# A change to a kernel

A Trainium2 kernel in Tile for eight cores. Each change is traced through the code before it is run; then its result is given, and at the end why.

## The inputs

From the reference program:

~~~python
D_MODEL = 1024
BATCH = 1
SEQ = 1024
DEPTH = 1
PLE_DIM = 256
MIX_WIDTH = D_MODEL
ATTN_WIDTH = MIX_WIDTH // 2
SGU_WIDTH = MIX_WIDTH - ATTN_WIDTH
HEAD_DIM = 64
N_ATTN_HEADS = ATTN_WIDTH // HEAD_DIM
N_SGU_GROUPS = 4
SGU_GROUP_DIM = SGU_WIDTH // N_SGU_GROUPS
SGU_CHUNK = 128
DILATION_PAIRS = ((128, 1), (512, 4), (2048, 16))
QBLK = 128
D_FF = ((8 * D_MODEL + 3 * 256 - 1) // (3 * 256)) * 256
PROJ_COLS = 3 * ATTN_WIDTH + 2 * SGU_WIDTH
EPS = 1e-6
NEG = -1e30
kernel_name = "hybrid_dilated_attn_gmlp_block"
_drawn_inputs = setup_float32
def setup_float32(seed: int = 0) -> dict:
    key = jax.random.key(0)
    ks = jax.random.split(key, 20)
    f32 = jnp.float32
    def nrm(k, shape, scale):
        return jax.random.normal(k, shape, f32) * scale
    def gain(k, shape):
        return 1.0 + 0.05 * jax.random.normal(k, shape, f32)
    L = DEPTH
    return {
        "x": jax.random.normal(ks[0], (BATCH, SEQ, D_MODEL), f32),
        "p": jax.random.normal(ks[1], (DEPTH, BATCH, SEQ, PLE_DIM), f32),
        "ln_pre_mix": gain(ks[2], (L, D_MODEL)),
        "w_in": nrm(ks[3], (L, D_MODEL, PROJ_COLS), D_MODEL ** -0.5),
        "sgu_ln_g": gain(ks[4], (L, SGU_GROUP_DIM)),
        "sgu_ln_b": nrm(ks[5], (L, SGU_GROUP_DIM), 0.02),
        "w_spatial": nrm(ks[6], (L, N_SGU_GROUPS, SGU_CHUNK, SGU_CHUNK), SGU_CHUNK ** -0.5),
        "b_spatial": gain(ks[7], (L, N_SGU_GROUPS, SGU_CHUNK)),
        "attn_out_norm": gain(ks[8], (L, ATTN_WIDTH)),
        "sgu_out_norm": gain(ks[9], (L, SGU_WIDTH)),
        "w_out": nrm(ks[10], (L, MIX_WIDTH, D_MODEL), MIX_WIDTH ** -0.5),
        "ln_post_mix": gain(ks[11], (L, D_MODEL)),
        "ln_pre_ffn": gain(ks[12], (L, D_MODEL)),
        "w_gate_up": nrm(ks[13], (L, D_MODEL, 2 * D_FF), D_MODEL ** -0.5),
        "w_down": nrm(ks[14], (L, D_FF, D_MODEL), D_FF ** -0.5),
        "ln_post_ffn": gain(ks[15], (L, D_MODEL)),
        "w_pe_gate": nrm(ks[16], (L, D_MODEL, D_MODEL), D_MODEL ** -0.5),
        "b_pe_gate": nrm(ks[17], (L, D_MODEL), 0.02),
        "w_pe_proj": nrm(ks[18], (L, PLE_DIM, D_MODEL), PLE_DIM ** -0.5),
    }
def setup_float32(seed=0):
    import zlib
    import numpy as np
    out = dict(_drawn_inputs(seed))
    spreads = {}
    factors = {'sgu_ln_g': 15.116, 'sgu_ln_b': 30.38, 'b_pe_gate': 29.152, 'b_spatial': 4.555}
    for name, (base, spread) in spreads.items():
        noise = np.random.default_rng([zlib.crc32(name.encode()), seed]).standard_normal(out[name].shape)
        drawn = base * np.exp(spread * noise) if base else spread * noise
        out[name] = __import__('jax').numpy.asarray(drawn.astype(out[name].dtype))
    for name, factor in factors.items():
        out[name] = (out[name] * factor).astype(out[name].dtype)
    return out
def setup_inputs():
    return {k: jnp.asarray(v).astype(jnp.bfloat16) for k, v in setup_float32(0).items()}
~~~

## The kernel

This version passes the check below.

~~~python
import numpy as np
import ml_dtypes
from concourse import mybir, bass
from concourse.replica_groups import (
    CoreAddress,
    get_cc_xor_peer_info,
    get_dma_mask_from_physical,
    logical_to_physical_core_id,
)
ACT = mybir.ActivationFunctionType
ALU = mybir.AluOpType
AX = mybir.AxisListType
ENG = mybir.EngineType
BF = mybir.dt.bfloat16
F32 = mybir.dt.float32
NEG = -1e30
EPS = 1e-6
def input_shard_spec():
    rows = ("core_a", "core_b", "hbm")
    return {"x": (None, rows, None), "p": (None, None, rows, None)}
def _mult(d):
    m = ((d >= 0) & (d <= 128)).astype(np.float64)
    m += (d >= 0) & (d <= 512) & (d % 4 == 0)
    m += (d >= 0) & (d % 16 == 0)
    return m
def _tables():
    bf = ml_dtypes.bfloat16
    rnd = lambda v: float(np.float32(v).astype(bf))
    best = None
    for i in range(128):
        c = 1.0 + i / 128.0
        err = max(abs(c * rnd(np.log(v) / c) - np.log(v)) for v in (2.0, 3.0))
        if best is None or err < best[0]:
            best = (err, c)
    c = best[1]
    p = np.arange(128)[:, None]
    q = np.arange(128)[None, :]
    negt = np.zeros((128, 8, 128))
    negm = np.zeros((128, 8, 128))
    for dl in range(8):
        m = _mult(128 * dl + q - p)
        negt[:, dl] = np.where(m > 0, np.log(np.maximum(m, 1)) / c, NEG)
        negm[:, 7 - dl] = np.where(_mult(128 * dl + p - q) > 0, 0.0, NEG)
    ctab = np.concatenate([np.eye(128), c * np.eye(128), negm.reshape(128, -1), negt.reshape(128, -1)], 1)
    j = np.arange(1024)
    ka = np.zeros((8, 3, 1024))
    for h in range(8):
        s = 2.0 ** -(h + 1)
        ka[h, 0] = 1.0
        ka[h, 1] = s * (j // 128 * 128)
        ka[h, 2] = s * (j % 128)
    return ctab.astype(np.float32).astype(bf), ka.astype(np.float32).astype(bf)
def kernel(tc, ins, outs):
    nc = tc.nc
    out = outs[0]
    ctab_np, ka_np = _tables()
    ctab_d = nc.inline_tensor(ctab_np, name="ctab_c")
    ka_d = nc.inline_tensor(ka_np, name="ka_c")
    last = []
    gate = []
    marks = {}
    def sync(a, b):
        tc.add_manual_dep(
            a.ins, b.ins.name,
            mybir.DependencyInfo(mybir.DependencyClass.Sync, mybir.DependencyReason.DATA),
            reason="pace",
        )
    def wload(o, i, depth=3):
        d = nc.sync.dma_start(out=o, in_=i)
        if depth and len(last) >= depth:
            sync(d, last[-depth])
        while gate:
            sync(d, gate.pop())
        last.append(d)
        return d
    with (
        tc.sbuf_pool(name="w", bufs=1) as W,
        tc.sbuf_pool(name="s", bufs=2) as S,
        tc.psum_pool(name="ps", bufs=4) as PP,
        tc.psum_pool(name="ps2", bufs=2) as PP2,
    ):
        def psum(dt=F32):
            return PP.tile([128, 512 if dt == F32 else 1024], dt, tag="ps", name="ps")
        def psum2():
            return PP2.tile([128, 1024], F32, tag="ps2", name="ps2")
        T = lambda shape, dt, name, **k: W.tile(shape, dt, name=name, **k)
        x_own = T([128, 1024], BF, "x_own")
        ctab = T([128, 2304], BF, "ctab")
        ident, identc = ctab[:, 0:128], ctab[:, 128:256]
        negm, negt = ctab[:, 256:1280], ctab[:, 1280:2304]
        gn1 = T([8, 128], BF, "gn1")
        gn2 = T([128, 256], BF, "gn2", tag="gn2x")[0:32, 0:128]
        gT = T([128, 32], F32, "gT")
        rowv = T([1, 3328], BF, "rowv")
        zt = T([128, 512], BF, "zt")
        ones1 = T([1, 128], BF, "ones1")
        neghalf = T([128, 8], F32, "neghalf")
        xnT = T([128, 8, 128], BF, "xnT")
        wqk = [T([128, 4, 1024], BF, "wqk0", tag="wA"), T([128, 4, 1024], BF, "wqk1")]
        wv = T([128, 8, 512], BF, "wv")
        w_uz = T([128, 8, 1024], BF, "w_uz", tag="wD")
        w_o = T([128, 8, 1024], BF, "w_o", tag="wC")
        wgu = T([128, 8, 2, 1408], BF, "wgu")
        wd = T([128, 11, 1024], BF, "wd")
        p_sb = T([128, 256], BF, "p_sb")
        ws_n = T([128, 4, 128], BF, "ws_n")
        gpm = T([128, 1024], BF, "gpm")
        gpf = T([128, 1024], BF, "gpf")
        lgb = T([128, 256], BF, "lgb")
        q_s = T([64, 8, 128], BF, "q_s", tag="mg")
        k_s = T([64, 8, 128], BF, "k_s", tag="m")
        Qr = T([128, 8, 128], BF, "Qr")
        Kr = T([128, 8, 128], BF, "Kr")
        v_s = T([128, 8, 65], BF, "v_s")
        v_r = T([128, 8, 65], BF, "v_r")
        a2a_in = T([128, 8, 64], BF, "a2a_in")
        a2a_out = T([128, 8, 64], BF, "a2a_out")
        fT = T([128, 2, 8, 128], BF, "fT")
        yrecv = T([128, 1024], BF, "yrecv")
        gat = [t[:].rearrange("p k n -> p (k n)").rearrange("p (c r n) -> p c r n", c=2, r=8)[:, c]
               for t in (wqk[1], wv) for c in range(2)]
        wi = ins["w_in"][0].rearrange("(k p) n -> p k n", p=128)
        warm = S.tile([128, 8], F32, name="warm", bufs=1)
        nc.vector.memset(zt[:], 0.0)
        nc.vector.memset(neghalf[:], -0.5)
        nc.scalar.dma_start(out=ctab[:, 0:256], in_=ctab_d[:, 0:256])
        wload(x_own[:], ins["x"][0], 0)
        nc.sync.dma_start(out=gn1[:], in_=ins["ln_pre_mix"][0].rearrange("(k p) -> k p", p=128))
        for k in range(4):
            wload(wqk[0][:, k, :], wi[:, k, 0:1024], 0)
        nc.vector.memset(ones1[:], 1.0)
        nc.vector.memset(Qr[64:96, :, :], 1.0)
        nc.vector.memset(Qr[64:65, :, :], 0.0)
        nc.vector.memset(v_s[:, :, 64:65], 1.0)
        nc.vector.memset(gn2, 0.0)
        nc.scalar.activation(warm[:], neghalf[:], ACT.Exp)
        with tc.collective(
            replica_groups=[list(range(8))],
            shared_outs=[Qr[0:64], Kr[0:64], v_r[:], a2a_out[:], fT[:], yrecv[:], wqk[1][:], wv[:]],
            sems=9,
        ) as cc, tc.manual_schedule(engines={ENG.PE, ENG.Activation, ENG.DVE, ENG.SP}):
            sem = cc.sems
            D = nc.sync.dma_start
            for k in range(4, 8):
                wload(wqk[k // 4][:, k % 4, :], wi[:, k, 0:1024], 0)
            D(out=rowv[:, 0:1024], in_=ins["ln_post_mix"][0:1, :])
            D(out=rowv[:, 1024:2048], in_=ins["ln_post_ffn"][0:1, :])
            D(out=rowv[:, 2048:2176], in_=ins["sgu_ln_g"][0:1, :])
            D(out=rowv[:, 2176:2304], in_=ins["sgu_ln_b"][0:1, :])
            pid = nc.sync.partition_id()
            par = pid % 2
            D(out=Kr[64:67, :, :], in_=ka_d[bass.ds(pid, 1), :, :].rearrange("a b (r c) -> (a b) r c", r=8))
            wload(negm, ctab_d[:, 256:1280], 0)
            def rms(ss, n, w=1):
                t = S.tile([128, w], F32, name="rt")
                if len(ss) == 1:
                    nc.gpsimd.tensor_scalar(t[:], ss[0], n * EPS, None, op0=ALU.add)
                else:
                    nc.gpsimd.tensor_scalar(t[:], ss[0], ss[1], n * EPS, op0=ALU.add, op1=ALU.add)
                r = S.tile([128, w], F32, name="rr", bufs=8)
                nc.gpsimd.tensor_tensor(r[:], t[:], neghalf[:, 0:w], op=ALU.pow)
                return r
            def tiny(name):
                return S.tile([128, 1], F32, name=name, bufs=2)
            def sq_act(src, acc):
                junk = S.tile([128, 512], BF, name="junk_a", bufs=2)
                return nc.scalar.activation(junk[:, 0:src.shape[-1]], src, ACT.Square, accum_out=acc)
            def dot_dve(a, b, acc, scale=1.0, init=0.0):
                junk = S.tile([128, 512], BF, name="junk_d", bufs=1)
                return nc.vector.tensor_tensor_reduce(junk[:, 0:a.shape[-1]], a, b, scale, init, ALU.mult, ALU.add, acc)
            def transposes(src, nk, dst=None):
                pt = psum(BF) if dst is None else dst
                for k in range(nk):
                    nc.tensor.transpose(pt[:, k * 128:(k + 1) * 128], src[:, k * 128:(k + 1) * 128], ident)
                return pt
            def evac_dve(dst, pt, k0, k1, gcol=None):
                v = pt[:, k0 * 128:k1 * 128].rearrange("p (k i) -> p k i", i=128)
                if gcol is None:
                    return nc.vector.tensor_copy(dst[:, k0:k1], v)
                g = gT[:, gcol + k0:gcol + k1].unsqueeze(2).to_broadcast([128, k1 - k0, 128])
                return nc.vector.tensor_tensor(dst[:, k0:k1], v, g, op=ALU.mult)
            def evac_act(dst, pt, k0, k1, gcol=None):
                if gcol is None:
                    return nc.scalar.copy(dst[:, k0:k1], pt[:, k0 * 128:k1 * 128].rearrange("p (k i) -> p k i", i=128))
                for k in range(k0, k1):
                    i = nc.scalar.activation(dst[:, k], pt[:, k * 128:(k + 1) * 128], ACT.Copy,
                                             scale=gT[:, gcol + k:gcol + k + 1])
                return i
            def clear(pt):
                nc.tensor.matmul(pt[:, 0:512], lhsT=zt[0:1, 0:128], rhs=zt[0:1, :], start=True, stop=False,
                                 skip_group_check=True)
            def dummy(pt, n):
                for _ in range(n):
                    nc.tensor.matmul(pt[:, 0:512], lhsT=zt[:, 0:128], rhs=zt[:], start=True, stop=True)
            pt0 = psum()
            dummy(pt0, 6)
            ssx = [tiny("ssx0"), tiny("ssx1")]
            dot_dve(x_own[:, 0:512], x_own[:, 0:512], ssx[0][:])
            sq_act(x_own[:, 512:1024], ssx[1][:])
            r_x = rms([ssx[0][:], ssx[1][:]], 1024)
            ssx_e = T([128, 1], F32, "ssx_e")
            nc.gpsimd.tensor_scalar(ssx_e[:], ssx[0][:], ssx[1][:], 1024 * EPS, op0=ALU.add, op1=ALU.add)
            pg = psum(BF)
            nc.tensor.transpose(pg[:, 0:8], gn1[:], ident[0:8, 0:8])
            nc.vector.tensor_scalar(gT[:, 0:8], pg[:, 0:8], 32.0, None, op0=ALU.mult)
            dummy(pt0, 2)
            xn = T([128, 1024], BF, "xn", tag="xn")
            pts = []
            for n in range(2):
                sl = slice(n * 512, (n + 1) * 512)
                nc.vector.tensor_scalar(xn[:, sl], x_own[:, sl], r_x[:], None, op0=ALU.mult)
                pts.append(transposes(xn[:, sl], 4))
            evac_dve(xnT[:, 0:4], pts[0], 0, 4, 0)
            evac_act(xnT[:, 4:8], pts[1], 0, 4, 4)
            pq = [psum(), psum()]
            for t in range(2):
                clear(pq[t])
            for k in range(8):
                for a in range(8):
                    nc.tensor.matmul(pq[a // 4][:, (a % 4) * 128:(a % 4 + 1) * 128],
                                     lhsT=wqk[k // 4][:, k % 4, a * 128:(a + 1) * 128], rhs=xnT[:, k, :],
                                     start=False, stop=(k == 7), skip_group_check=True)
            q_v = q_s[:].rearrange("p (a o) i -> p a o i", o=2)
            k_v = k_s[:].rearrange("p (a o) i -> p a o i", o=2)
            for o in range(2):
                ps_ = slice(64 * o, 64 * o + 64)
                evq = nc.scalar.activation(q_v[:, :, o, :], pq[0][ps_, :].rearrange("p (a i) -> p a i", a=4),
                                           ACT.Copy, scale=0.125)
                evk = nc.vector.tensor_copy(k_v[:, :, o, :], pq[1][ps_, :].rearrange("p (a i) -> p a i", a=4))
            n_a = 0
            for d, sr in ((Qr, q_s), (Kr, k_s)):
                n_a += cc.remote_dma_broadcast_einops(d[0:64], sr[:], remote_sem=sem[0], rearrange="R p S f -> S p R f")
            cc.wait_inc(sem[0], n_a, acquire=[Qr[0:64], Kr[0:64]])
            wload(w_uz[:, 0:4, 512:1024], wi[:, 0:4, 2048:2560])
            gate.extend([evq, evk])
            wload(w_uz[:, 4:8, 512:1024], wi[:, 4:8, 2048:2560])
            wload(negt, ctab_d[:, 1280:2304])
            D(out=rowv[:, 2304:3328], in_=ins["b_pe_gate"][0:1, :])
            D(out=gn2[0:8, :], in_=ins["ln_pre_ffn"][0].rearrange("(k p) -> k p", p=128))
            D(out=gn2[8:12, :], in_=ins["attn_out_norm"][0].rearrange("(k p) -> k p", p=128))
            D(out=gn2[12:16, :], in_=ins["sgu_out_norm"][0].rearrange("(k p) -> k p", p=128))
            D(out=gn2[16:20, :], in_=ins["b_spatial"][0])
            for n in range(2):
                wload(wv[:, 4 * n:4 * n + 4, :], wi[:, 4 * n:4 * n + 4, 1024:1536])
            wload(ws_n[:], ins["w_spatial"][0].rearrange("g i j -> i g j"))
            wload(w_uz[:, 0:4, 0:512], wi[:, 0:4, 1536:2048])
            wload(p_sb[:], ins["p"][0, 0])
            marks["wu1"] = wload(w_uz[:, 4:8, 0:512], wi[:, 4:8, 1536:2048])
            wout = ins["w_out"][0].rearrange("(k p) n -> p k n", p=128)
            for n in range(2):
                for kk in (1, 0):
                    d = wload(w_o[:, 4 * kk:4 * kk + 4, n * 512:(n + 1) * 512],
                              wout[:, 4 * kk:4 * kk + 4, n * 512:(n + 1) * 512])
                    marks[f"wo{n}{kk}"] = d
            late = T([128, 7424], BF, "late", tag="wD")
            ysend = late[:, 6400:7424]
            wpp = late[:, 0:2048].rearrange("p (k n) -> p k n", k=2)
            wload(wpp, ins["w_pe_proj"][0].rearrange("(k p) n -> p k n", p=128))
            gsrc = ins["w_gate_up"][0].rearrange("(k p) n -> p k n", p=128)
            dsrc = ins["w_down"][0]
            def load_gu(t0, t1):
                for j in range(2):
                    wload(wgu[:, :, j, t0 * 128:t1 * 128],
                          gsrc[:, :, bass.ds(par * 1408 + 2816 * j + t0 * 128, (t1 - t0) * 128)])
                    marks[f"gu{t0}{j}"] = last[-1]
            def load_wd(t0, t1):
                wload(wd[:, t0:t1, :],
                      dsrc[bass.ds(par * 1408 + t0 * 128, (t1 - t0) * 128), :].rearrange("(t p) n -> p t n", p=128))
            for t0 in range(0, 11, 2):
                t1 = min(t0 + 2, 11)
                load_gu(t0, t1)
                load_wd(t0, t1)
            wpg = T([128, 8, 1024], BF, "wpg", tag="wC")
            pgs = ins["w_pe_gate"][0].rearrange("(k p) n -> p k n", p=128)
            for n in range(4):
                wload(wpg[:, 2 * n:2 * n + 2, :], pgs[:, 2 * n:2 * n + 2, :])
            mx = T([128, 8], F32, "mx")
            mxb = T([128, 8], BF, "mxb")
            GR = [(0, 4), (4, 6), (6, 8)]
            PS = {}
            def s_mm(i):
                pS = PS[i] = psum2()
                w = (i + 1) * 128
                for lo in range(0, w, 512):
                    hi = min(lo + 512, w)
                    nc.tensor.matmul(pS[:, lo:hi], lhsT=Qr[0:67, i, :], rhs=Kr[0:67, lo // 128:hi // 128, :],
                                     start=True, stop=True)
            def s_red(i):
                w = (i + 1) * 128
                junk = S.tile([128, 1024], BF, name="junk_m", bufs=2)
                nc.vector.tensor_tensor_reduce(junk[:, 0:w], PS[i][:, 0:w], negm[:, (7 - i) * 128:1024], 1.0, NEG,
                                               ALU.add, ALU.max, mx[:, i:i + 1])
            def neg_max(g):
                a, b = GR[g]
                nc.vector.tensor_scalar(mxb[:, a:b], mx[:, a:b], -1.0, None, op0=ALU.mult)
            def put_max(g):
                a, b = GR[g]
                pm = psum(BF)
                for i in range(a, b):
                    nc.tensor.transpose(pm[0:1, (i - a) * 128:(i - a + 1) * 128], mxb[:, i:i + 1], ident)
                nc.scalar.copy(Qr[64:65, a:b, :], pm[0:1, 0:(b - a) * 128].rearrange("p (b i) -> p b i", i=128))
            E = {}
            def st_pass(g):
                a, b = GR[g]
                bank, used, part = None, 0, []
                def flush():
                    nonlocal bank
                    if bank is None:
                        return
                    e = T([128, used], BF, f"e{g}_{part[0][0]}")
                    nc.scalar.activation(e[:], bank[:, 0:used], ACT.Exp)
                    for j, q0, off in part:
                        E[g, j] = (e, q0, off)
                    bank = None
                for j in range(b):
                    q0 = max(j, a)
                    n = (b - q0) * 128
                    if bank is not None and used + n > 512:
                        flush()
                    if bank is None:
                        bank, used, part = psum(), 0, []
                    o = bank[:, used:used + n]
                    nc.tensor.matmul(o, lhsT=Kr[0:67, j, :], rhs=Qr[0:67, q0:b, :], start=True, stop=False)
                    nc.tensor.matmul(o, lhsT=identc, rhs=negt[:, (q0 - j) * 128:(b - j) * 128], start=False, stop=True)
                    part.append((j, q0, used))
                    used += n
                flush()
            def pv_pass(g):
                a, b = GR[g]
                po = psum()
                for i in range(a, b):
                    for j in range(i + 1):
                        e, q0, off = E[g, j]
                        s = off + (i - q0) * 128
                        nc.tensor.matmul(po[:, (i - a) * 65:(i - a + 1) * 65], lhsT=e[:, s:s + 128], rhs=v_r[:, j, :],
                                         start=(j == 0), stop=(j == i))
                pov = po[:, 0:(b - a) * 65].rearrange("p (i d) -> p i d", d=65)
                rd = S.tile([128, 4, 1], F32, name="rd")
                nc.vector.reciprocal(rd[:, 0:b - a], pov[:, :, 64:65])
                marks["pv"] = nc.vector.tensor_tensor(a2a_in[:, a:b, :], pov[:, :, 0:64],
                                        rd[:, 0:b - a].to_broadcast([128, b - a, 64]), op=ALU.mult)
            uz = T([128, 1024], BF, "uz", tag="uz")
            u, z = uz[:, 0:512], uz[:, 512:1024]
            def uz_half(n, pu, k0=0, k1=8):
                for k in range(k0, k1):
                    nc.tensor.matmul(pu[:], lhsT=xnT[:, k, :], rhs=w_uz[:, k, n * 512:(n + 1) * 512],
                                     start=(k == 0), stop=(k == 7))
            def uz_gelu(n, pu):
                nc.scalar.activation(uz[:, n * 512:(n + 1) * 512], pu[:], ACT.Gelu_apprx_tanh)
            def v_part():
                pv = psum()
                for k in range(8):
                    nc.tensor.matmul(pv[:], lhsT=xnT[:, k, :], rhs=wv[:, k, :], start=(k == 0), stop=(k == 7))
                evv = nc.scalar.copy(v_s[:, :, 0:64], pv[:].rearrange("p (h d) -> p h d", h=8))
                n_v = cc.remote_dma_broadcast_einops(v_r[:], v_s[:], remote_sem=sem[1], rearrange="R p S f -> S p R f")
                cc.wait_inc(sem[1], n_v, acquire=[v_r[:]])
                sync(marks["wu1"], evv)
            def bcast(dst, c0, n, scale):
                for lo in range(0, n, 512):
                    w = min(512, n - lo)
                    pb = psum()
                    nc.tensor.matmul(pb[:, 0:w], lhsT=ones1[:], rhs=rowv[:, c0 + lo:c0 + lo + w], start=True, stop=True)
                    nc.scalar.activation(dst[:, lo:lo + w], pb[:, 0:w], ACT.Copy, scale=scale)
            pz = psum()
            bcast(gpm, 0, 1024, 32.0)
            bcast(lgb, 2048, 256, 1.0)
            bcast(gpf, 1024, 1024, 32.0)
            dummy(pz, 2)
            nc.scalar.activation(warm[:], neghalf[:], ACT.Gelu_apprx_tanh)
            dummy(pz, 3)
            for i in range(3):
                s_mm(i)
                s_red(i)
            s_mm(3)
            s_red(3)
            neg_max(0)
            s_mm(4)
            s_red(4)
            uz_half(1, pz, 0, 4)
            s_mm(5)
            s_red(5)
            neg_max(1)
            put_max(0)
            s_mm(6)
            s_red(6)
            uz_half(1, pz, 4, 8)
            uz_gelu(1, pz)
            s_mm(7)
            s_red(7)
            neg_max(2)
            put_max(1)
            pg2 = psum(BF)
            nc.tensor.transpose(pg2[:, 0:32], gn2, ident[0:32, 0:32])
            nc.vector.tensor_scalar(gT[:, 8:16], pg2[:, 0:8], 32.0, None, op0=ALU.mult)
            nc.vector.tensor_scalar(gT[:, 16:24], pg2[:, 8:16], 512.0 ** 0.5, None, op0=ALU.mult)
            nc.vector.tensor_copy(gT[:, 24:28], pg2[:, 16:20])
            st_pass(0)
            mv = T([128, 4, 2], F32, "mv")
            for g in range(4):
                st = S.tile([128, 6], F32, name="st")
                nc.vector.bn_stats(st[:], z[:, g * 128:(g + 1) * 128])
                nc.vector.bn_aggr(mv[:, g, :], st[:])
            r_z = rms([mv[:, :, 1]], 1, 4)
            wsm = T([128, 4, 128], BF, "wsm", tag="sgt")
            nc.gpsimd.affine_select(wsm[:], ws_n[:], pattern=[[0, 4], [-1, 128]], compare_op=ALU.is_ge, fill=0.0,
                                    base=0, channel_multiplier=1)
            zn = T([128, 4, 128], BF, "zn")
            for g in range(4):
                nc.vector.tensor_scalar(zn[:, g, :], z[:, g * 128:(g + 1) * 128], mv[:, g, 0:1], r_z[:, g:g + 1],
                                        op0=ALU.subtract, op1=ALU.mult)
            nc.vector.tensor_tensor(zn[:], zn[:], lgb[:, 0:128].unsqueeze(1).to_broadcast([128, 4, 128]), op=ALU.mult)
            nc.vector.tensor_tensor(zn[:], zn[:], lgb[:, 128:256].unsqueeze(1).to_broadcast([128, 4, 128]), op=ALU.add)
            v_part()
            put_max(2)
            st_pass(1)
            wsT = T([128, 4, 128], BF, "wsT")
            evac_dve(wsT, transposes(wsm[:].rearrange("p g j -> p (g j)"), 4), 0, 4)
            st_pass(2)
            pmx = psum()
            for g in range(4):
                nc.tensor.matmul(pmx[:, g * 128:(g + 1) * 128], lhsT=wsT[:, g, :], rhs=zn[:, g, :], start=True, stop=True)
            mixb = T([128, 4, 128], BF, "mixb", tag="xn")
            nc.vector.tensor_tensor(mixb[:], pmx[:].rearrange("p (g c) -> p g c", g=4),
                                    gT[:, 24:28].unsqueeze(2).to_broadcast([128, 4, 128]), op=ALU.add)
            pv_pass(0)
            pv_pass(1)
            pv_pass(2)
            n_o = cc.remote_dma_broadcast_einops(a2a_out[:], a2a_in[:], remote_sem=sem[2], rearrange="R p S f -> S p R f")
            cc.wait_inc(sem[2], n_o, acquire=[a2a_out[:]])
            sync(marks["wo10"], marks["pv"])
            pu0 = psum()
            uz_half(0, pu0)
            pTt = T([128, 2, 128], BF, "pTt", tag="gn2x")
            ptp = transposes(p_sb, 2)
            nc.vector.tensor_copy(pTt[:], ptp[:, 0:256].rearrange("p (k i) -> p k i", k=2))
            pd = psum()
            dummy(pd, 5)
            uz_gelu(0, pu0)
            sg = T([128, 512], BF, "sg", tag="sgt")
            nc.vector.tensor_tensor(sg[:], mixb[:].rearrange("p g c -> p (g c)"), u, op=ALU.mult)
            ss_s = tiny("ss_s")
            sq_act(sg[:], ss_s[:])
            r_s = rms([ss_s[:]], 512)
            sT = T([128, 4, 128], BF, "sT")
            evac_dve(sT, transposes(sg, 4), 0, 4, 20)
            ag = a2a_out[:].rearrange("p r f -> p (r f)")
            aT = T([128, 4, 128], BF, "aT")
            evac_dve(aT, transposes(ag, 4), 0, 4, 16)
            ss_a = tiny("ss_a")
            sq_act(ag, ss_a[:])
            r_a = rms([ss_a[:]], 512)
            t_s = T([128, 1024], F32, "t_s", tag="ts")
            for n in range(2):
                p2 = psum()
                for k in range(4):
                    nc.tensor.matmul(p2[:], lhsT=sT[:, k, :], rhs=w_o[:, 4 + k, n * 512:(n + 1) * 512],
                                     start=(k == 0), stop=(k == 3))
                nc.scalar.activation(t_s[:, n * 512:(n + 1) * 512], p2[:], ACT.Copy, scale=r_s[:])
            m = T([128, 1024], BF, "m", tag="m")
            mg = T([128, 1024], BF, "mg", tag="mg")
            h = T([128, 1024], F32, "h")
            hb = T([128, 1024], BF, "hb", tag="uz")
            f = T([128, 1024], BF, "f", tag="xn")
            ssm = [tiny("ssm0"), tiny("ssm1")]
            bb = [0.0, tiny("bb0")[:], tiny("bb1")[:]]
            cg = [tiny("cg0"), tiny("cg1")]
            for n in range(2):
                sl = slice(n * 512, (n + 1) * 512)
                p1 = psum()
                for k in range(4):
                    nc.tensor.matmul(p1[:], lhsT=aT[:, k, :], rhs=w_o[:, k, sl], start=(k == 0), stop=(k == 3))
                nc.vector.scalar_tensor_tensor(m[:, sl], p1[:], r_a[:], t_s[:, sl], op0=ALU.mult, op1=ALU.add)
                sq_act(m[:, sl], ssm[n][:])
                nc.vector.tensor_tensor(mg[:, sl], m[:, sl], gpm[:, sl], op=ALU.mult)
                sq_act(mg[:, sl], cg[n][:])
            for n in range(2):
                sl = slice(n * 512, (n + 1) * 512)
                dot_dve(x_own[:, sl], mg[:, sl], bb[n + 1], 2.0, bb[n])
            r_m = rms([ssm[0][:], ssm[1][:]], 1024)
            P = nc.gpsimd
            c_s, t1, t2 = tiny("c_s"), tiny("t1"), tiny("t2")
            nc.vector.tensor_tensor(c_s[:], cg[0][:], cg[1][:], op=ALU.add)
            P.tensor_scalar(t1[:], c_s[:], r_m[:], bb[2], op0=ALU.mult, op1=ALU.add)
            P.tensor_scalar(t2[:], t1[:], r_m[:], ssx_e[:], op0=ALU.mult, op1=ALU.add)
            r_f = S.tile([128, 1], F32, name="rf", bufs=1)
            P.tensor_tensor(r_f[:], t2[:], neghalf[:, 0:1], op=ALU.pow)
            for n in range(2):
                sl = slice(n * 512, (n + 1) * 512)
                nc.vector.scalar_tensor_tensor(h[:, sl], mg[:, sl], r_m[:], x_own[:, sl], op0=ALU.mult, op1=ALU.add)
            nc.scalar.activation(f[:, 640:1024], h[:, 640:1024], ACT.Copy, scale=r_f[:])
            nc.vector.tensor_scalar(f[:, 0:640], h[:, 0:640], r_f[:], None, op0=ALU.mult)
            pd = psum()
            dummy(pd, 6)
            pp_ = psum2()
            for n in range(2):
                sl = slice(n * 512, (n + 1) * 512)
                for k in range(2):
                    nc.tensor.matmul(pp_[:, sl], lhsT=pTt[:, k, :], rhs=wpp[:, k, sl], start=(k == 0), stop=(k == 1))
            pph = late[:, 2048:3072]
            dummy(pd, 6)
            pts = [transposes(f[:, 0:640], 5), transposes(f[:, 640:1024], 3)]
            evac_dve(fT[:, 0, 0:5], pts[0], 0, 5, 8)
            evf = evac_act(fT[:, 0, 5:8], pts[1], 0, 3, 13)
            for n in range(2):
                sl = slice(n * 512, (n + 1) * 512)
                nc.scalar.activation(pph[:, sl], pp_[:, sl], ACT.Copy, scale=0.5)
            def to_peer(dst, src, s):
                for arm in tc.SwitchCoreId([ENG.Pool], n=128):
                    pi = get_cc_xor_peer_info(arm.logical, 1)
                    cc.remote_dma(dst, src, remote_sem=s, pid=pi.peer_pid, routing_id=pi.peer_routing_id,
                                  dma_engine_mask=pi.peer_dma_mask)
                    cc.wait_inc(s, bin(pi.peer_dma_mask).count("1"), acquire=[dst])
            to_peer(fT[:, 1], fT[:, 0], sem[3])
            sync(marks["gu41"], evf)
            nc.scalar.activation(warm[:], neghalf[:], ACT.Silu)
            nc.gpsimd.tensor_copy(hb[:], h[:])
            aF = T([128, 11, 2, 128], BF, "aF", tag="wA")
            yp = psum2()
            pgus = {}
            def gate_up(t, s0, s1):
                if t not in pgus:
                    pgus[t] = psum()
                for j in range(2):
                    for k in range(8):
                        nc.tensor.matmul(pgus[t][:, j * 256 + s0 * 128:j * 256 + s1 * 128],
                                         lhsT=wgu[:, k, j, t * 128:(t + 1) * 128], rhs=fT[:, s0:s1, k, :],
                                         start=(k == 0), stop=(k == 7))
            def glu(t):
                sl_ = S.tile([128, 256], BF, name="sl_")
                nc.scalar.activation(sl_[:], pgus[t][:, 0:256], ACT.Silu)
                nc.vector.tensor_tensor(aF[:, t].rearrange("p s i -> p (s i)"), pgus[t][:, 256:512], sl_[:], op=ALU.mult)
            def down(o, s, t, lo, hi):
                nc.tensor.matmul(o[:, lo:hi], lhsT=aF[:, t, s, :], rhs=wd[:, t, lo:hi], start=(t == 0), stop=(t == 10))
            gate_up(0, 0, 1)
            gate_up(1, 0, 1)
            gate_up(0, 1, 2)
            glu(0)
            gate_up(1, 1, 2)
            glu(1)
            for t in range(2, 13):
                if t < 11:
                    gate_up(t, 0, 2)
                    glu(t)
                for n in range(2):
                    down(yp, 1, t - 2, n * 512, (n + 1) * 512)
            nc.scalar.copy(ysend[:, 0:512], yp[:, 0:512])
            nc.vector.tensor_copy(ysend[:, 512:1024], yp[:, 512:1024])
            to_peer(yrecv[:], ysend, sem[4])
            hpp = T([128, 1024], F32, "hpp", tag="ts")
            CO = [(0, 512), (512, 768), (768, 1024)]
            yo = [psum(), psum(), psum2()]
            y = T([128, 1024], F32, "y", tag="yy")
            yg = late[:, 3072:4096]
            h2T = late[:, 4096:5120].rearrange("p (k i) -> p k i", k=8)
            ssy = T([128, 4], F32, "ssy")
            def own_down(c):
                lo, hi = CO[c]
                for t in range(11):
                    nc.tensor.matmul(yo[c][:, 0:hi - lo], lhsT=aF[:, t, 0, :], rhs=wd[:, t, lo:hi],
                                     start=(t == 0), stop=(t == 10))
            def own_add(c):
                lo, hi = CO[c]
                nc.vector.tensor_tensor(y[:, lo:hi], yo[c][:, 0:hi - lo], yrecv[:, lo:hi], op=ALU.add)
                sq_act(y[:, lo:hi], ssy[:, c:c + 1])
                nc.vector.tensor_tensor(yg[:, lo:hi], y[:, lo:hi], gpf[:, lo:hi], op=ALU.mult)
            for n in range(2):
                sl = slice(n * 512, (n + 1) * 512)
                nc.vector.tensor_tensor(hpp[:, sl], pph[:, sl], h[:, sl], op=ALU.add)
            own_down(0)
            own_add(0)
            ph = [psum(), psum()]
            for n in range(2):
                clear(ph[n])
                for k in range(4):
                    kk = 4 * n + k
                    nc.tensor.matmul(ph[n][:, k * 128:(k + 1) * 128], lhsT=hb[:, kk * 128:(kk + 1) * 128], rhs=ident,
                                     start=False, stop=False, skip_group_check=True)
            own_down(1)
            own_add(1)
            own_down(2)
            nc.gpsimd.tensor_tensor(ssy[:, 3:4], ssy[:, 0:1], ssy[:, 1:2], op=ALU.add)
            own_add(2)
            r_y = rms([ssy[:, 3:4], ssy[:, 2:3]], 1024)
            dg = T([128, 128], BF, "dg")
            nc.vector.tensor_scalar(dg[:], ident, r_y[:], None, op0=ALU.mult)
            pes = [psum()[:, 0:256], psum()[:, 0:256]]
            pd2 = [psum2(), psum2()]
            pes += [t[:, 0:256] for t in pd2]
            for c in range(4):
                nc.tensor.matmul(pes[c], lhsT=ones1[:], rhs=rowv[:, 2304 + c * 256:2560 + c * 256], start=True, stop=False,
                                 skip_group_check=True)
            dummy(pd2[1][:, 512:1024], 5)
            for k in range(8):
                nc.tensor.matmul(ph[k // 4][:, (k % 4) * 128:(k % 4 + 1) * 128], lhsT=yg[:, k * 128:(k + 1) * 128],
                                 rhs=dg[:], start=False, stop=True, skip_group_check=True)
            evac_act(h2T[:, 0:4], ph[0], 0, 4)
            evac_dve(h2T[:, 4:8], ph[1], 0, 4)
            og = out[0].rearrange("(r p) n -> p r n", p=128)
            hp = late[:, 5120:6144]
            for c in range(4):
                cs = slice(c * 256, (c + 1) * 256)
                for k in range(8):
                    nc.tensor.matmul(pes[c], lhsT=h2T[:, k, :], rhs=wpg[:, k, cs], start=False, stop=(k == 7),
                                     skip_group_check=True)
                nc.vector.scalar_tensor_tensor(hp[:, cs], yg[:, cs], r_y[:], hpp[:, cs], op0=ALU.mult, op1=ALU.add)
                th = S.tile([128, 256], BF, name="th")
                nc.scalar.activation(th[:], pes[c], ACT.Tanh, scale=0.5)
                o1 = S.tile([128, 256], BF, name="o1")
                nc.vector.tensor_tensor(o1[:], th[:], pph[:, cs], op=ALU.mult)
                o2 = S.tile([128, 256], BF, name="o2", bufs=4)
                nc.vector.tensor_tensor(o2[:], o1[:], hp[:, cs], op=ALU.add)
                for arm in tc.SwitchCoreId([ENG.Pool], n=128):
                    r = arm.logical % 8
                    base = arm.logical - r
                    dst = logical_to_physical_core_id(base, 0)
                    ca = CoreAddress.from_physical(dst)
                    masks = [get_dma_mask_from_physical(logical_to_physical_core_id(base + i, 0), dst) for i in range(8)]
                    cc.remote_dma(gat[c][:, r, :], o2[:], remote_sem=sem[5 + c], pid=ca.pnc, routing_id=ca.rid,
                                  dma_engine_mask=masks[r])
                    if r == 0:
                        cc.wait_inc(sem[5 + c], sum(bin(m_).count("1") for m_ in masks), acquire=[gat[c]])
                nc.sync.dma_start(out=og[:, :, cs], in_=gat[c])
~~~

## The check

Each version is built for the chip and then run in the instruction-level simulator with its race detector on. The run must end, and the outputs must be finite and agree with the reference within bounds. A version can fail by a data race, a semaphore race, a deadlock, NaN or inf, wrong values, a read of memory that it has not written, or a refusal by the build. The simulator fills memory that was never written with NaN and refuses most reads of bytes that still belong to an earlier tile. Tile gives a tile its slot at its first write; tiles of one tag take their slots in the order in which the code first writes them, while other ready work may be reordered; a deadlock over slots is found when the kernel is built.

## Change 1, to the kernel above

~~~diff
--- before.py
+++ after.py
@@ -95,6 +95,7 @@
         zt = T([128, 512], BF, "zt")
         ones1 = T([1, 128], BF, "ones1")
         neghalf = T([128, 8], F32, "neghalf")
+        poshalf = T([128, 1], F32, "poshalf")
         xnT = T([128, 8, 128], BF, "xnT")
         wqk = [T([128, 4, 1024], BF, "wqk0", tag="wA"), T([128, 4, 1024], BF, "wqk1")]
         wv = T([128, 8, 512], BF, "wv")
@@ -123,6 +124,7 @@
         warm = S.tile([128, 8], F32, name="warm", bufs=1)
         nc.vector.memset(zt[:], 0.0)
         nc.vector.memset(neghalf[:], -0.5)
+        nc.vector.memset(poshalf[:], 0.5)
         nc.scalar.dma_start(out=ctab[:, 0:256], in_=ctab_d[:, 0:256])
         wload(x_own[:], ins["x"][0], 0)
         nc.sync.dma_start(out=gn1[:], in_=ins["ln_pre_mix"][0].rearrange("(k p) -> k p", p=128))
@@ -354,7 +356,7 @@
                 evv = nc.scalar.copy(v_s[:, :, 0:64], pv[:].rearrange("p (h d) -> p h d", h=8))
                 n_v = cc.remote_dma_broadcast_einops(v_r[:], v_s[:], remote_sem=sem[1], rearrange="R p S f -> S p R f")
                 cc.wait_inc(sem[1], n_v, acquire=[v_r[:]])
-                sync(marks["wu1"], evv)
+                sync(marks["wo01"], evv)
             def bcast(dst, c0, n, scale):
                 for lo in range(0, n, 512):
                     w = min(512, n - lo)
@@ -364,31 +366,29 @@
             pz = psum()
             bcast(gpm, 0, 1024, 32.0)
             bcast(lgb, 2048, 256, 1.0)
-            bcast(gpf, 1024, 1024, 32.0)
-            dummy(pz, 2)
             nc.scalar.activation(warm[:], neghalf[:], ACT.Gelu_apprx_tanh)
-            dummy(pz, 3)
             for i in range(3):
                 s_mm(i)
                 s_red(i)
+                if i > 0:
+                    uz_half(1, pz, 2 * i - 2, 2 * i)
             s_mm(3)
             s_red(3)
             neg_max(0)
             s_mm(4)
             s_red(4)
-            uz_half(1, pz, 0, 4)
             s_mm(5)
             s_red(5)
             neg_max(1)
             put_max(0)
+            uz_half(1, pz, 4, 8)
+            uz_gelu(1, pz)
             s_mm(6)
             s_red(6)
-            uz_half(1, pz, 4, 8)
-            uz_gelu(1, pz)
+            put_max(1)
             s_mm(7)
             s_red(7)
             neg_max(2)
-            put_max(1)
             pg2 = psum(BF)
             nc.tensor.transpose(pg2[:, 0:32], gn2, ident[0:32, 0:32])
             nc.vector.tensor_scalar(gT[:, 8:16], pg2[:, 0:8], 32.0, None, op0=ALU.mult)
@@ -438,25 +438,28 @@
             uz_gelu(0, pu0)
             sg = T([128, 512], BF, "sg", tag="sgt")
             nc.vector.tensor_tensor(sg[:], mixb[:].rearrange("p g c -> p (g c)"), u, op=ALU.mult)
-            ss_s = tiny("ss_s")
+            ag = a2a_out[:].rearrange("p r f -> p (r f)")
+            ss_a, ss_s = tiny("ss_a"), tiny("ss_s")
+            q_s, q_h, q_e = tiny("q_s"), tiny("q_h"), tiny("q_e")
+            sq_act(ag, ss_a[:])
             sq_act(sg[:], ss_s[:])
-            r_s = rms([ss_s[:]], 512)
+            nc.gpsimd.tensor_scalar(q_s[:], ss_s[:], 512 * EPS, None, op0=ALU.add)
+            nc.gpsimd.tensor_tensor(q_h[:], q_s[:], poshalf[:], op=ALU.pow)
+            r_a = rms([ss_a[:]], 512)
+            nc.gpsimd.tensor_scalar(q_e[:], q_s[:], 1024 * EPS, None, op0=ALU.mult)
             sT = T([128, 4, 128], BF, "sT")
             evac_dve(sT, transposes(sg, 4), 0, 4, 20)
-            ag = a2a_out[:].rearrange("p r f -> p (r f)")
+            agn = T([128, 512], BF, "agn", tag="agn")
+            nc.vector.tensor_scalar(agn[:], ag, r_a[:], q_h[:], op0=ALU.mult, op1=ALU.mult)
             aT = T([128, 4, 128], BF, "aT")
-            evac_dve(aT, transposes(ag, 4), 0, 4, 16)
-            ss_a = tiny("ss_a")
-            sq_act(ag, ss_a[:])
-            r_a = rms([ss_a[:]], 512)
-            t_s = T([128, 1024], F32, "t_s", tag="ts")
-            for n in range(2):
-                p2 = psum()
+            pm_ = [psum(), psum()]
+            def mix(n, k0, lhs):
                 for k in range(4):
-                    nc.tensor.matmul(p2[:], lhsT=sT[:, k, :], rhs=w_o[:, 4 + k, n * 512:(n + 1) * 512],
-                                     start=(k == 0), stop=(k == 3))
-                nc.scalar.activation(t_s[:, n * 512:(n + 1) * 512], p2[:], ACT.Copy, scale=r_s[:])
-            m = T([128, 1024], BF, "m", tag="m")
+                    nc.tensor.matmul(pm_[n][:], lhsT=lhs[:, k, :], rhs=w_o[:, k0 + k, n * 512:(n + 1) * 512],
+                                     start=(k0 == 4 and k == 0), stop=(k0 == 0 and k == 3))
+            mix(0, 4, sT)
+            evac_dve(aT, transposes(agn, 4), 0, 4, 16)
+            mix(1, 4, sT)
             mg = T([128, 1024], BF, "mg", tag="mg")
             h = T([128, 1024], F32, "h")
             hb = T([128, 1024], BF, "hb", tag="uz")
@@ -466,17 +469,17 @@
             cg = [tiny("cg0"), tiny("cg1")]
             for n in range(2):
                 sl = slice(n * 512, (n + 1) * 512)
-                p1 = psum()
-                for k in range(4):
-                    nc.tensor.matmul(p1[:], lhsT=aT[:, k, :], rhs=w_o[:, k, sl], start=(k == 0), stop=(k == 3))
-                nc.vector.scalar_tensor_tensor(m[:, sl], p1[:], r_a[:], t_s[:, sl], op0=ALU.mult, op1=ALU.add)
-                sq_act(m[:, sl], ssm[n][:])
-                nc.vector.tensor_tensor(mg[:, sl], m[:, sl], gpm[:, sl], op=ALU.mult)
+                mix(n, 0, aT)
+                sq_act(pm_[n][:], ssm[n][:])
+                nc.vector.tensor_tensor(mg[:, sl], pm_[n][:], gpm[:, sl], op=ALU.mult)
+            for n in range(2):
+                sl = slice(n * 512, (n + 1) * 512)
                 sq_act(mg[:, sl], cg[n][:])
-            for n in range(2):
-                sl = slice(n * 512, (n + 1) * 512)
                 dot_dve(x_own[:, sl], mg[:, sl], bb[n + 1], 2.0, bb[n])
-            r_m = rms([ssm[0][:], ssm[1][:]], 1024)
+            t_m = tiny("t_m")
+            nc.gpsimd.tensor_scalar(t_m[:], ssm[0][:], ssm[1][:], q_e[:], op0=ALU.add, op1=ALU.add)
+            r_m = tiny("r_m")
+            nc.gpsimd.tensor_tensor(r_m[:], t_m[:], neghalf[:, 0:1], op=ALU.pow)
             P = nc.gpsimd
             c_s, t1, t2 = tiny("c_s"), tiny("t1"), tiny("t2")
             nc.vector.tensor_tensor(c_s[:], cg[0][:], cg[1][:], op=ALU.add)
@@ -497,13 +500,18 @@
                 for k in range(2):
                     nc.tensor.matmul(pp_[:, sl], lhsT=pTt[:, k, :], rhs=wpp[:, k, sl], start=(k == 0), stop=(k == 1))
             pph = late[:, 2048:3072]
-            dummy(pd, 6)
+            pgf = psum2()
+            for n in range(2):
+                nc.tensor.matmul(pgf[:, n * 512:(n + 1) * 512], lhsT=ones1[:], rhs=rowv[:, 1024 + n * 512:1536 + n * 512],
+                                 start=True, stop=True)
+            dummy(pd, 4)
             pts = [transposes(f[:, 0:640], 5), transposes(f[:, 640:1024], 3)]
             evac_dve(fT[:, 0, 0:5], pts[0], 0, 5, 8)
             evf = evac_act(fT[:, 0, 5:8], pts[1], 0, 3, 13)
             for n in range(2):
                 sl = slice(n * 512, (n + 1) * 512)
                 nc.scalar.activation(pph[:, sl], pp_[:, sl], ACT.Copy, scale=0.5)
+            nc.scalar.activation(gpf[:], pgf[:], ACT.Copy, scale=32.0)
             def to_peer(dst, src, s):
                 for arm in tc.SwitchCoreId([ENG.Pool], n=128):
                     pi = get_cc_xor_peer_info(arm.logical, 1)
@@ -546,7 +554,7 @@
             nc.scalar.copy(ysend[:, 0:512], yp[:, 0:512])
             nc.vector.tensor_copy(ysend[:, 512:1024], yp[:, 512:1024])
             to_peer(yrecv[:], ysend, sem[4])
-            hpp = T([128, 1024], F32, "hpp", tag="ts")
+            hpp = T([128, 1024], F32, "hpp")
             CO = [(0, 512), (512, 768), (768, 1024)]
             yo = [psum(), psum(), psum2()]
             y = T([128, 1024], F32, "y", tag="yy")
@@ -597,6 +605,8 @@
             evac_dve(h2T[:, 4:8], ph[1], 0, 4)
             og = out[0].rearrange("(r p) n -> p r n", p=128)
             hp = late[:, 5120:6144]
+            def put_rest(c):
+                nc.sync.dma_start(out=og[:, 1:8, c * 256:(c + 1) * 256], in_=gat[c][:, 1:8, :])
             for c in range(4):
                 cs = slice(c * 256, (c + 1) * 256)
                 for k in range(8):
@@ -615,8 +625,12 @@
                     dst = logical_to_physical_core_id(base, 0)
                     ca = CoreAddress.from_physical(dst)
                     masks = [get_dma_mask_from_physical(logical_to_physical_core_id(base + i, 0), dst) for i in range(8)]
-                    cc.remote_dma(gat[c][:, r, :], o2[:], remote_sem=sem[5 + c], pid=ca.pnc, routing_id=ca.rid,
-                                  dma_engine_mask=masks[r])
-                    if r == 0:
-                        cc.wait_inc(sem[5 + c], sum(bin(m_).count("1") for m_ in masks), acquire=[gat[c]])
-                nc.sync.dma_start(out=og[:, :, cs], in_=gat[c])
+                    if r != 0:
+                        cc.remote_dma(gat[c][:, r, :], o2[:], remote_sem=sem[5 + c], pid=ca.pnc, routing_id=ca.rid,
+                                      dma_engine_mask=masks[r])
+                    else:
+                        cc.wait_inc(sem[5 + c], sum(bin(m_).count("1") for m_ in masks[1:]), acquire=[gat[c]])
+                nc.sync.dma_start(out=og[:, 0, cs], in_=o2[:])
+                if c > 0:
+                    put_rest(c - 1)
+            put_rest(3)
~~~

### Trace

1. The diff, hunk by hunk.
   - `poshalf` [128,1] F32 is added to pool W and memset to 0.5.
   - The pacing edge on `evv` moves from `wu1` to `wo01`.
   - The early `gpf` broadcast and `dummy(pz, ...)` go. `uz_half(1, pz, ...)` runs as k 0..2, 2..4, 4..8. `uz_gelu(1)` and `put_max(1)` move earlier.
   - The mixing block changes: `q_s`, `q_h`, `q_e`, `agn` and `pm_` are new, while `t_s`, `m` and `r_s` go. SGU and attention products accumulate in one bank.
   - `r_m` is built from `t_m`.
   - `gpf` is filled through a `psum2` tile, `pgf`.
   - `hpp` loses the tag `ts`.
   - In the final gather core 0 no longer sends, the count uses `masks[1:]`, and the output DMA is split.

2. Pacing. `sync(marks["wo01"], evv)` makes the first w_out load wait for the copy of `pv`. That copy needs `wv`, `negt` and `w_uz[..., 512:1024]`, and all of these loads precede `wo01` on SP. `wu1` keeps its depth edge through `last[-depth]`. No cycle forms.

3. Is `pz` complete? For i=1 the range is 0..2, for i=2 it is 2..4, and then 4..8 follows. `start` is at k=0 and `stop` at k=7, with `uz_gelu(1, pz)` after them. Every k appears once, and interleaved matmuls go to other tiles.

4. Does the earlier `put_max(1)` disturb scores? It writes `Qr[64:65, 4:6]`. `s_mm(4)` and `s_mm(5)` precede it, and `s_mm(7)` reads only `Qr[0:67, 7]`. `neg_max(1)` precedes it on DVE. `PS` uses two slots, so `s_mm(6)` needs `s_red(4)` and `s_mm(7)` needs `s_red(5)`; both were issued earlier.

5. Algebra. Let q_s = ss_s + 512·EPS = 1/r_s². `agn` is ag·r_a·sqrt(q_s), so the PSUM sum is m/r_s. Its square sum needs the epsilon 1024·EPS·q_s, which is `q_e`. Then `mg*r_m` equals the old product, and `t1`, `t2` keep their homogeneity. Values agree within rounding.

6. The shadowed name `q_s`: the [64,8,128] tile is last used in the first broadcast and in `q_v`, both before the rebinding. No later read wants the old one.

7. PSUM. `mix(0,4,sT)` starts bank 0, then `transposes(agn, 4)` fills another tile, then `mix(1,4,sT)` starts another bank. Each `pm_[n]` holds one open group, started at k0=4, k=0 and stopped at k0=0, k=3. At most `pm_[0]`, the transposes and `pm_[1]` are needed together with `sT`'s evacuated tile: four slots.

8. `sq_act(pm_[n][:], ...)` on ScalarE and `nc.vector.tensor_tensor(mg..., pm_[n][:], ...)` both read one bank. The Trainium skill's PSUM page makes even read against read a collision. Both accesses are within a single tensor, and Tile serializes same-bank pairs of two engines. The suspicion is closed. VectorE has only one PSUM input there.

9. `pgf`: the slices of `rowv` are 1024..1536 and 1536..2048, one bank each. `pp_` and `pgf` take the two `ps2` slots. `yp` needs one freed by the `pph` activations, which read `pp_` and stand before `yp`'s first matmul in the code. `gpf` is written before `own_add`. No cycle appears.

10. Gather. Seven senders write `gat[c][:, 1..7]` of core 0, and `masks[1:]` counts seven. `og[:, 0, cs]` comes from `o2`, `put_rest` reads only 1:8 after the acquire, and the regions are disjoint. `o2` has four slots for four trips. On other cores `gat` holds weights already loaded, so no unwritten bytes are read.

11. GpSimd operands (`q_s`, `q_h`, `q_e`, `t_m`, `r_m`) are all SBUF F32 columns. `poshalf` is written at the start.

12. SBUF, since large tiles nearly fill it. Bytes per partition, padded to 32, pool W first:
   - wgu 45056, wd 22528, wA 8192, wqk1 8192, wv 8192, wD 16384, wC 16384: 124928.
   - x_own 2048, ctab 4608, gn1 256, gn2x 512, gT 128, rowv 6656, zt 1024, ones1 256, neghalf 32, poshalf 32: 15552, giving 140480.
   - xnT 2048, p_sb 512, ws_n 1024, gpm 2048, gpf 2048, lgb 512: 8192, giving 148672.
   - mg 2048, m 2048 (still held by `k_s`), Qr 2048, Kr 2048, v_s 1056, v_r 1056, a2a 2048, fT 4096, yrecv 2048: 18496, giving 167168.
   - xn 2048, uz 2048, and ssx_e, mx, mxb, mv, ssy at 32 each, dg 256: 4512, giving 171680.
   - e tiles: columns 512+384+384, 512+512+384, 512+512+512+384 make 4608, so 9216, giving 180896.
   - sgt, zn, wsT, sT, aT, agn at 1024: 6144, giving 187040.
   - h, hpp, y: 12288, giving 199328.

13. Pool S: junk_a 2048, junk_d 1024, junk_m 4096, sl_, th, o1 1024 each, o2 2048: 12288. warm 32, rt 64, rr 256, rd 64, st 64, rf 32: 512. The `tiny` names are ssx0, ssx1, ss_a, ss_s, q_s, q_h, q_e, ssm0, ssm1, bb0, bb1, cg0, cg1, t_m, r_m, c_s, t1, t2: 18 × 2 × 32 = 1152. Total: 213280.

14. The Trainium skill's SBUF page gives 224 KiB active less 16 KiB of descriptor scratch, about 208 KiB, or 212992. The sum exceeds it by 288. Before the change, agn 1024, five tiny names 320 and poshalf 32 were absent: 211904, which fits with 1088 to spare. Removing `t_s` saves nothing because `hpp` still needs 4096, and removing `m` saves nothing because `k_s` keeps tag `m`. So 1376 bytes are added against 1088 free.

15. The uncertain part is the "about" in 208 KiB and the padding of four-byte columns; unpadded, the 36 small slots would save 1008 bytes and the total would fit. With the stated 32-byte padding it does not. No race, deadlock or wrong value turned up elsewhere. The forecast is a refusal for space, by a narrow margin, which would come at build time ahead of anything else.

Verdict before the run: the build refuses it (chance of passing: 37 in 100).

### Result

The version was refused by the build.

~~~text
ValueError: Not enough space for pool "s" with 13.625 kb per partition, max_allocated=0 in MemoryType.SB. There was 13.1875 kb per partition left
Pool allocated at kernel.py:91
~~~

## Trying a fix

Steps 12 to 14 found it. Step 13's sum for pool "s", 13952 bytes, is exactly the message's 13.625 kb; 13.1875 kb is 13504, so 448 bytes must go. Every `tiny` name is used once, so its second buffer is waste: 18 × 32 = 576 bytes.

~~~diff
--- before.py
+++ after.py
@@ -164,5 +164,5 @@
                 return r
             def tiny(name):
-                return S.tile([128, 1], F32, name=name, bufs=2)
+                return S.tile([128, 1], F32, name=name, bufs=1)
             def sq_act(src, acc):
                 junk = S.tile([128, 512], BF, name="junk_a", bufs=2)
~~~

Pool "s" falls to 13376 bytes against the 13504 left, with 128 to spare, provided the pool sum stays exact as the message suggests. No `tiny` name is allocated twice, so a single buffer adds no wait and no slot cycle. The remaining risk is a second fault in the new mixing block or the split gather that the refusal hid; the PSUM slots, pacing edges and announced counts look sound. Chance of passing: 85 in 100.

The patched version passed the check.

The pass confirms that the shortage was the only fault this check finds: pool `s` now recounts to 13376 bytes, 128 under the 13504 that were left. The patched version was not run on a chip. The patch cures the fault for the check. It adds no order and gives up no overlap, because each `tiny` name is allocated once and never used its second buffer. The whole of change 1 stays.

## Why change 1 failed

A pool reserves, for each tag, its padded size times `bufs`, whether or not the second buffer is ever written, and pool `s` gets only what pool `W`, allocated first, leaves. The earlier kernel was protected by 928 spare bytes by this count, and 1376 added less 928 is the shortage. The tag rule also explains why dropping `t_s` and `m` freed nothing: `hpp` and `k_s` keep those bytes.

On a chip. The build refuses this version, so no program exists and nothing reaches a chip.

The trace in hindsight. Steps 12 to 14 decided it, and step 13's pool sum holds exactly. Step 14 took 212992 as the room: "The sum exceeds it by 288" is right against that figure, but the message gives a shortage of 448. Pool `W` recounts to 199328, and with the 13504 bytes left that makes 212832, so "1088 to spare" becomes 928. The printed lines do not show where the other 160 bytes go. Step 4: "`s_mm(7)` reads only `Qr[0:67, 7]`" leaves out its `rhs`, which reads `Kr[0:67, ...]`; `put_max` writes no `Kr`, so the conclusion holds. Step 15's doubt about padding is settled: the 13952 needs the 32-byte padding. The patched version passed, which bears out the steps that found no race, deadlock or wrong value elsewhere.

To carry over. When a change adds tiles to nearly full SBUF pools, add every tag at its padded size times its `bufs`, where a tag's size is that of its largest tile, and credit a removed tile only with the bytes by which that sum falls; treat "about 208 KiB" as a limit that may be some bytes lower.
